# A change to a kernel

A Trainium2 kernel in raw Bass. Each change is traced through the code before it is run; then its result is given, and at the end why.

## The inputs

From the reference program:

~~~python
D_MODEL = 1024
BATCH = 1
SEQ = 1024
DEPTH = 1
DEC_BATCH = 8
DEC_SEQ = 1
PAST_LEN = 1024
PAGE_SIZE = 128
D_RNN = D_MODEL
LRU_BLOCKS = 4
LRU_BW = D_RNN // LRU_BLOCKS
CONV_W = 4
LRU_C = 8.0
NSA_HEADS = 8
NSA_KV = 2
NSA_GRP = NSA_HEADS // NSA_KV
NSA_HD = 64
CMP_STRIDE = 16
CMP_LEN = 2 * CMP_STRIDE
CMP_HID = 2 * NSA_HD
SEL_BLK = 64
TOP_N = 16
WINDOW = 512
Q_BLOCK = 128
MEM_HEADS = 4
MEM_HD = 128
N_MEM = 256
REL_BUCKETS = 32
REL_MAX_DIST = 128
D_FF = -(-8 * D_MODEL // (3 * 256)) * 256
N_BRANCH = 3
EPS = 1e-6
NEG = -1e30
FORCE_SCORE = 1e6
SPLITS = (D_RNN, D_RNN, NSA_HEADS * NSA_HD, 3 * 2 * NSA_KV * NSA_HD, 3 * NSA_HEADS, MEM_HEADS * MEM_HD, N_BRANCH * D_MODEL)
N_IN = sum(SPLITS)
kernel_name = 'griffin_nsa_memory_hybrid_step'
~~~

The reference program's inputs, by name, type and shape:

~~~text
x_prompt: float32 [1, 1024, 1024]
x_sample: float32 [8, 1, 1024]
mem_prompt: float32 [1, 256, 1024]
cache_cmp_kv: float32 [1, 80, 128, 2, 2, 64]
cache_sel_kv: float32 [1, 80, 128, 2, 2, 64]
page_table: int32 [8, 8]
cache_win_kv: float32 [1, 8, 512, 2, 2, 64]
cache_mem_kv: float32 [1, 8, 256, 2, 4, 128]
state_lru_h: float32 [1, 8, 1024]
state_conv: float32 [1, 8, 3, 1024]
rel_bias: float32 [32, 8]
norm_mix: float32 [1, 1024]
w_in: float32 [1, 1024, 6936]
conv_w: float32 [1, 4, 1024]
conv_b: float32 [1, 1024]
w_lru_a: float32 [1, 4, 256, 256]
b_lru_a: float32 [1, 1024]
w_lru_i: float32 [1, 4, 256, 256]
b_lru_i: float32 [1, 1024]
lru_lambda: float32 [1, 1024]
g_nsa_q: float32 [1, 64]
g_nsa_k: float32 [1, 3, 64]
pe_cmp_k: float32 [1, 32, 64]
w_cmp_k1: float32 [1, 2048, 128]
w_cmp_k2: float32 [1, 128, 64]
pe_cmp_v: float32 [1, 32, 64]
w_cmp_v1: float32 [1, 2048, 128]
w_cmp_v2: float32 [1, 128, 64]
norm_mem: float32 [1, 1024]
w_mem_kv: float32 [1, 1024, 1024]
g_mem_q: float32 [1, 128]
g_mem_k: float32 [1, 128]
w_up_a: float32 [1, 1024, 1024]
w_up_b: float32 [1, 512, 1024]
w_up_m: float32 [1, 512, 1024]
w_o: float32 [1, 1024, 1024]
norm_ffn: float32 [1, 1024]
w_ffn_gate: float32 [1, 1024, 2816]
w_ffn_up: float32 [1, 1024, 2816]
w_ffn_down: float32 [1, 2816, 1024]
~~~

## The kernel

This version passes the check below. Parts that the changes do not touch are left out, as marked.

~~~python
from contextlib import ExitStack
import math
import numpy as np
import concourse.bass as bass
from concourse import mybir
F32 = mybir.dt.float32
F32R = mybir.dt.float32r
I32 = mybir.dt.int32
ACT = mybir.ActivationFunctionType
ALU = mybir.AluOpType
AX = mybir.AxisListType.X
P = 128
D = 1024
KT = D // P
NP_ = 1024
NS = 8
# ... lines 17 to 20 left out
G, R, HD = 2, 4, 64
MH = 4
QT = NP_ // P
PAGES = 8
NCMP = 63
NCK = 64
WIN = 512
FFG = 11
EPS = 1e-6
NEGV = -1e30
RLEN, RMAX = 512, 360
CU = 120
# ... lines 33 to 38 stand in the diff
def sb_of(nc, ctx, tag):
    return lambda name, shape, dt=F32: ctx.enter_context(nc.sbuf_tensor(f"{tag}_{name}", shape, dt))
def ps_of(nc, ctx, tag):
    return lambda name, shape: ctx.enter_context(nc.psum_tensor(f"{tag}_{name}", shape, F32))
PHASE_SEMS = {"last": [], "now": []}
# ... lines 44 to 46 left out
    def sem(name):
        s = ctx.enter_context(nc.semaphore(f"{tag}_{name}"))
        PHASE_SEMS["now"].append(s)
        return s
# ... lines 51 to 59 left out
def front(nc, d, per, h_hi, h_lo, ahead):
    NRAW, NW, NZ = 3, 3, 4
# ... lines 62 to 81 left out
    with ExitStack() as ctx:
        sb, sem = sb_of(nc, ctx, "fr"), sem_of(nc, ctx, "fr")
# ... lines 84 to 86 left out
        raw = sb("raw", [P, NRAW, KT, P])
        w_hi = sb("w_hi", [P, NW, KT, P], F32R)
        w_lo = sb("w_lo", [P, NW, KT, P], F32R)
# ... lines 90 to 99 left out
        w_in = [sem(f"w_in{s}") for s in range(NRAW)]
# ... lines 101 to 143 left out
        def _(sp):
            clear_last(sp)
            def w_load(w):
                if w >= NRAW:
                    sp.wait_ge(wlo_done, w - NRAW + 1)
                k, u = W[w]
                sp.dma_start(raw[:, w % NRAW], (d["w_in"] if k == "t" else d["w_mem"])[u]).then_inc(w_in[w % NRAW], 16)
# ... lines 151 to 173 left out
            w_load(0)
            x_load(0)
            sp.dma_start(per["vec"][:], d["vec"]).then_inc(vec_in, 16)
            w_load(1)
            for k in range(1, KT):
                x_load(k)
                if k == 4:
                    sp.dma_start(per["ones"][:], d["ones"]).then_inc(one_in, 16)
                    w_load(2)
# ... lines 183 to 191 left out
            for n in range(NI + 2):
                if n + 3 < len(W):
                    w_load(n + 3)
                if n == 5:
                    sp.dma_start(ahead["rel"][:], d["rel"]).then_inc(ahead_in, 16)
                    sp.dma_start(ahead["hot"][:], d["hot"]).then_inc(ahead_in, 16)
                    sp.dma_start(ahead["pt"][:], d["page_table"]).then_inc(ahead_in, 16)
                    sp.dma_start(ahead["nm"][:], d["nm_kc"]).then_inc(ahead_in, 16)
                if n in (7, 9):
                    kv = (n - 7) // 2
                    sp.dma_start(ahead["w1"][:, kv], d["w_c1"][kv]).then_inc(ahead_in, 16)
# ... lines 203 to 216 left out
        def _(pool):
            def w_low(w):
                pool.wait_ge(whi_done, w + 1)
                pool.tensor_tensor(w_lo[:, w % NW], raw[:, w % NRAW], w_hi[:, w % NW].bitcast(F32),
                                   ALU.subtract).then_inc(wlo_done, 1)
            pool.memset(graw[:], 0.0).then_inc(clr_done, 1)
            w_low(0)
            w_low(1)
            w_low(2)
            pool.wait_ge(ghi_done, 1)
            pool.tensor_tensor(gw[:, :, 32:32 + GC], graw[:, :, 32:32 + GC], gw[:, :, 0:GC].bitcast(F32),
                               ALU.subtract).then_inc(glo_done, 1)
            for w in range(3, len(W)):
                w_low(w)
        @block.scalar
        def _(act):
            def w_high(w):
                act.wait_ge(w_in[w % NRAW], 16 * (w // NRAW + 1))
                if w >= NW:
                    act.wait_ge(mm_done, pos[w - NW] + 1)
                act.activation(w_hi[:, w % NW], raw[:, w % NRAW], ACT.Copy).then_inc(whi_done, 1)
            def x_high(k):
                act.wait_ge(x_in[k], 16)
                act.activation(h_hi[:, k, 0:T], x[:, k, 0:T], ACT.Identity, scale=per["vec"][:, V_MIX + k:V_MIX + k + 1])
# ... lines 241 to 262 left out
            def turned(n):
# ... lines 264 to 267 left out
                if kind(n) == "tok":
                    act.activation(o_of(n)[:, 0:NP_].rearrange("p (b n) -> p b n", b=2), bank[:, 6:8, :],
                                   ACT.Copy).then_inc(t_done, 1)
                else:
                    act.activation(o_of(n), bank[:, 6, 0:NMEM], ACT.Copy).then_inc(t_done, 1)
# ... lines 273 to 286 left out
            act.activation(gw[:], graw[:], ACT.Copy).then_inc(ghi_done, 1)
            for n in range(2):
                act.wait_ge(mm_done, n + 1)
                act.activation(z_of(n).rearrange("p (c n) -> p c n", c=NCH), acc[n][:, :, 0:CW], ACT.Copy).then_inc(raw_ev, 1)
# ... lines 291 to 306 left out
        def _(pe):
# ... lines 308 to 340 left out
            def products(n, k):
                s = n % 2
                if kind(n) == "gate":
                    for p, h in enumerate((h_hi, h_lo)):
# ... lines 345 to 350 left out
                hi, lo = (hm_hi, hm_lo) if mem else (h_hi, h_lo)
                for p, (a, h) in enumerate(((w_hi, hi), (w_hi, lo), (w_lo, hi))):
# ... lines 353 to 390 left out
        def _(dve):
# ... lines 392 to 426 left out
            for k in range(KT):
                dve.wait_ge(xhi_done, k + 1)
                dve.scalar_tensor_tensor(h_lo[:, k, 0:T], x[:, k, 0:T], per["vec"][:, V_MIX + k:V_MIX + k + 1],
                                         h_hi[:, k, 0:T].bitcast(F32), ALU.mult, ALU.subtract)
                dve.scalar_tensor_tensor(hm_lo[:, k], x[:, k, T:XC], per["vec"][:, V_MEM + k:V_MEM + k + 1],
                                         hm_hi[:, k].bitcast(F32), ALU.mult, ALU.subtract).then_inc(xlo_done, 1)
# ... lines 433 to 443 left out
            for n in range(2):
                dve.wait_ge(raw_ev, n + 1)
                dve.tensor_tensor(z_of(n), z_of(n), rstd[:, 0:T], ALU.mult).then_inc(ev_done, 1)
            for n in range(2, NI):
# ... lines 448 to 462 stand in the diff
        lo = sb("lo", [P, 2, SEQ, NCK])
        hd = sb("hd", [P, 2, SEQ, NCK])
        kc = sb("kc", [P, SEQ * NCK])
        sq = sb("sq", [P, SEQ * NCK])
        vc = zc[0:NCK].rearrange("p k n -> p (k n)")[:, 0:SEQ * P].rearrange("p (s n) -> p s n", n=P)
        ps_lo = [ps(f"lo{s}", [P, NS, NCK]) for s in range(2)]
        ps_hi = [ps(f"hi{s}", [P, NS, NCK]) for s in range(2)]
        ps_pr = [ps(f"pr{s}", [P, 8, NCK]) for s in range(2)]
        ps_o = ps("o", [P, NS * NCK])
        ps_p = ps("p", [P, 8, NCK])
# ... lines 473 to 478 stand in the diff
                                                                 sem("c_out"))
        sq_done, ms_mm, rt_done, rc_done, kc_done = sem("sq_done"), sem("ms_mm"), sem("rt_done"), sem("rc_done"), sem("kc_done")
        block = ctx.enter_context(nc.Block())
        COMBOS = [(kv, g) for kv in range(2) for g in range(2)]
        CUTS = (0, 20, 42, NS * PAGES)
        def table(h):
            flat = lo[:].rearrange("p s b c -> p (s b c)")
            return f[:, h] if h < 4 else flat[:, (h - 4) * RLEN:(h - 3) * RLEN] if h < 6 else (kc, sq)[h - 6][:, 0:RLEN]
        def table_bank(h):
            return (ps_lo[0], ps_lo[1], ps_hi[0], ps_hi[1])[h % 4][:].rearrange("p b c -> p (b c)")
        def pages(eng, part, first, last):
            with eng.Fori(first, last) as i:
                page = eng.value_load(pt[0:1, bass.ds(i, 1)], min_val=0, max_val=d["cmp_pool"].shape[0] - 1)
                eng.dma_start(pool_x[:, bass.ds(i, 1), :].rearrange("p a n -> p (a n)"),
                              d["cmp_pool"][bass.ds(page, 1)].rearrange("a p n -> p (a n)")).then_inc(pg_in[part], 16)
# ... lines 494 to 499 stand in the diff
            sp.dma_start(zc[:, 0, :], d["z"][U_CMPK][:, 0:NP_]).then_inc(zc_in, 16)
            sp.dma_start(zc[:, 1, :], d["z"][U_CMPV][:, 0:NP_]).then_inc(zc_in, 16)
            for kv in range(2):
                sp.dma_start(w2[:, kv], d["w_c2"][kv]).then_inc(w_in, 16)
            pages(sp, 0, 0, 8)
            sp.wait_ge(zr_done, 2)
            for g in range(2):
                for s in range(2):
                    sp.dma_start(cp[s * HD:(s + 1) * HD, :, g].rearrange("p k a c -> p k (a c)"),
                                 zr[g * HD:(g + 1) * HD, :, s]).then_inc(cp_in, 16)
            for h in range(8):
# ... lines 511 to 516 stand in the diff
            sp.dma_start(d["vc"], vc).then_inc(c_out, 16)
            sp.wait_ge(c_out, 32)
            sp.wait_ge(f_out, 16 * 8)
        @block.vector
        def _(dve):
# ... lines 522 to 527 left out
            for kv in range(2):
                dve.tensor_copy(zr[:, kv].rearrange("p s (a c) -> p s a c", a=8),
# ... lines 530 to 536 left out
            for n, (kv, g) in enumerate(COMBOS):
                s = n % 2
                dve.wait_ge(lo_ev, 2 * n + 2)
                dve.tensor_tensor(hd[:, s, 0:NS, 0:NCMP], lo[:, s, 0:NS, 0:NCMP], ps_hi[s][:, :, 1:NCK], ALU.add).then_inc(sum_done, 1)
                dve.tensor_tensor(hd[:, s, NS, 0:NCMP], lo[:, s, NS, 0:NCMP], ps_pr[s][:, 1, 1:NCK], ALU.add).then_inc(sum_done, 1)
                if kv == 0:
                    if g == 1:
                        dve.wait_ge(o_mm, 2)
                        dve.tensor_copy(kc[:, 0:NS * NCK], ps_o[:]).then_inc(o_ev, 1)
                        dve.tensor_copy(kc[:, NS * NCK:], ps_p[:, 0, :]).then_inc(o_ev, 1)
# ... lines 547 to 549 left out
                        dve.scalar_tensor_tensor(kc[:], kc[:], nm[:, P + 1:P + 2], sq[:], ALU.mult, ALU.mult).then_inc(kc_done, 1)
                else:
                    dve.wait_ge(o_mm, n + 1)
                    dve.tensor_copy(vc[:, 0:NS, g * HD:(g + 1) * HD], ps_o[0:NCK, :].rearrange("p (b n) -> p b n", b=NS)).then_inc(o_ev, 1)
                    dve.tensor_copy(vc[:, NS, g * HD:(g + 1) * HD], ps_p[0:NCK, 0, :]).then_inc(o_ev, 1)
                    if n == 3:
                        dve.wait_ge(o_ev, 6)
        @block.scalar
        def _(act):
            pages(act, 1, CUTS[1], CUTS[2])
            act.wait_ge(pos_done, 1)
# ... lines 561 to 566 stand in the diff
                act.activation(lo[:, s, 0:NS], ps_lo[s][:], ACT.Identity, bias=pos[:, kv:kv + 1]).then_inc(lo_ev, 1)
                act.activation(lo[:, s, NS], ps_pr[s][:, 0], ACT.Identity, bias=pos[:, kv:kv + 1]).then_inc(lo_ev, 1)
                act.wait_ge(sum_done, 2 * n + 2)
                act.activation(hd[:, s, :, 0:NCMP], hd[:, s, :, 0:NCMP], ACT.Gelu_apprx_tanh).then_inc(act_done, 1)
                if n == 1:
# ... lines 572 to 574 left out
                    act.activation(sq[:, 0:NS * NCK], ps_o[:], ACT.Sqrt, bias=nm[:, P:P + 1])
                    act.activation(sq[:, NS * NCK:], ps_p[:, 0, :], ACT.Sqrt, bias=nm[:, P:P + 1]).then_inc(rt_done, 1)
        @block.tensor
        def _(pe):
            def table_product(h):
                if h >= 4:
                    pe.wait_ge(bias_ev, h - 3)
                pe.matmul(table_bank(h), rel[:, h, :], hot[:], start=True, stop=True).then_inc(bias_mm, 1)
            for h in range(4):
                table_product(h)
            for kv, v0 in enumerate((V_PEK, V_PEV)):
                for i in range(16):
                    mm = pe.matmul(ps_p[:, 0, kv:kv + 1], w1[:, kv, i, :], per["vec"][:, v0 + i:v0 + i + 1],
# ... lines 588 to 591 left out
            pe.wait_ge(cp_in, 64)
            def samples(n):
# ... lines 594 to 597 left out
                for half, o in ((0, ps_lo[s]), (1, ps_hi[s])):
                    for a in range(8):
                        c0 = ((kv * 2 + g) * 8 + a) * 8
                        mm = pe.matmul(o[:].rearrange("p b c -> p (b c)").rearrange("p (i c) -> p i c", c=8),
                                       w1[:, kv, half * 8 + a, :], pool_x[:, :, c0:c0 + 8], start=(a == 0), stop=(a == 7))
                mm.then_inc(mm_done, 1)
            def prompt(n):
# ... lines 605 to 608 left out
                for half in range(2):
                    for a in range(8):
                        pe.matmul(ps_pr[s][:, half, :], w1[:, kv, half * 8 + a, :], cp[:, kv, g, a, :],
                                  start=(a == 0), stop=(a == 7))
            def output(n):
# ... lines 614 to 621 left out
                else:
# ... lines 623 to 626 left out
                    for b in range(NS):
                        pe.matmul(ps_o[0:NCK, b * HD:(b + 1) * HD], hd[:, s, b], w2[:, 1, :], start=True, stop=True)
                    mm = pe.matmul(ps_p[0:NCK, 0, :], hd[:, s, NS], w2[:, 1, :], start=True, stop=True)
# ... lines 630 to 633 left out
            pe.wait_ge(w_in, 32)
# ... lines 635 to 642 left out
            pe.wait_ge(sq_done, 1)
            pe.wait_ge(o_ev, 2)
            pe.matmul(ps_o[:], nm[:, 0:P], sq[:, 0:NS * NCK], start=True, stop=True)
            pe.matmul(ps_p[:, 0, :], nm[:, 0:P], sq[:, NS * NCK:], start=True, stop=True).then_inc(ms_mm, 1)
            prompt(3)
# ... lines 648 to 660 stand in the diff
    def at(J):
        b, j = J // NJ, J % NJ
        return b, b // 2, j // NH, HALF[j % NH]
    def tiles(J):
        _, qt, _, (_, br) = at(J)
# ... lines 666 to 668 left out
    def width(J):
        return NCMP if branch(J) == "cmp" else tiles(J)[1] * P
# ... lines 671 to 691 left out
    for n in range(NBLK):
# ... lines 693 to 701 left out
        assert unit_at[4 * n + 3] + 4 <= SIG[n] + 10
    q_at = {NJ * b + 8: (b + 1, 0) for b in range(NB - 1)}
    q_at.update({NJ * b + 2: (b, 1) for b in range(NB)})
    END = SIG[-1] + 19
    LAST = max(NST + 2, END)
    with ExitStack() as ctx:
        sb, ps, sem = sb_of(nc, ctx, "att"), ps_of(nc, ctx, "att"), sem_of(nc, ctx, "att")
# ... lines 709 to 733 stand in the diff
        q_raw = per["rstd"][:, T:XC].rearrange("p (g n) -> p g n", g=G)
        xc = sb("xc", [P, 2, T])
        ri = sb("ri", [P, 4, T])
        r, ig = ri[:, 0:2], ri[:, 2:4]
# ... lines 738 to 744 left out
        k_raw = [pr[:], xc[:, :, 0:NP_], ptr[:, 0, 0:G * NCK].rearrange("p (g n) -> p g n", g=G)]
# ... lines 746 to 750 left out
        f_in, f_out = [sem("f_in0"), sem("f_in1")], [sem(f"f_out{s}") for s in range(4)]
        f_hi, f_lo, f_mm, f_ev = (sem(x) for x in ("f_hi", "f_lo", "f_mm", "f_ev"))
# ... lines 753 to 774 left out
        def gate_use(n, e):
            t, which, half = e // 4, e // 2 % 2, e % 2
            return t, (wa, wi)[which], half * 512, 2 * which + t
        @block.sync
# ... lines 779 to 786 stand in the diff
                sp.wait_ge(f_ev, g + 1)
                sp.dma_start(d["z"][UNITS[u]][:, c * CW:(c + 1) * CW], zf[:, g % 4]).then_inc(f_out[g % 4], 16)
            def unit_stored(u):
                for g in range(3 * u, 3 * u + 3):
                    sp.wait_ge(f_out[g % 4], 16 * (g // 4 + 1))
            def q_load(b, s):
                if b + s:
                    sp.wait_ge(q_lo, 2 * b + s)
                src = d["zn"][2 + 2 * (b % 2) + s][:, (b // 2) * P:(b // 2 + 1) * P].rearrange("(g p) n -> p g n", g=G)
# ... lines 796 to 802 left out
            def recurrence(n, k, m):
                if k == 0:
# ... lines 805 to 809 left out
                    sp.dma_start(xp[:, :, CWD - 1:], d["z"][U_LX + 2 * n:U_LX + 2 * n + 2].rearrange("a p n -> p a n")).then_inc(xp_in, 16)
# ... lines 811 to 821 left out
                        unit_stored(u)
                    sp.wait_ge(b_done, 2 * n + 2)
                    sp.dma_start(e_[:], d["z"][U_LG + 2 * n:U_LG + 2 * n + 2].rearrange("a p n -> p a n")).then_inc(lg_in, 16)
                if m == 17:
# ... lines 826 to 833 stand in the diff
                src = keys[x]
                for half in range(2):
                    sp.dma_start(k_raw[x][half * HD:(half + 1) * HD], src.rearrange("(g p) n -> p g n", g=G)).then_inc(k_in, 16)
            sp.dma_start(near[:].rearrange("p g r n -> p (g r) n"),
                         bass.AP(d["dist"].tensor, RMAX - P, [[8 * RLEN - 1, P], [RLEN, 8], [1, 2 * P]])).then_inc(c_in, 16)
            sp.dma_start(strip, bass.AP(d["dist"].tensor, 16 * 40 - 505, [[8 * RLEN - 1, P], [RLEN, 8], [1, 384]])).then_inc(c_in, 16)
            w_load(2)
# ... lines 841 to 844 left out
            sp.dma_start(cmask[:], d["cmask"][:, 56:56 + NCMP]).then_inc(c_in, 16)
            w_load(3)
# ... lines 847 to 851 left out
            for J in range(LAST):
                b, j = J // NJ, J % NJ
                for u in range(NU):
                    if u >= 4 and unit_at[u - 4] + 2 == J or u == 4 and unit_at[0] + 2 < 0 and J == 0:
                        w_load(u)
# ... lines 857 to 880 left out
            sp.wait_ge(y_out, 32 * NBLK)
        @block.gpsimd
        def _(pool):
            pool.memset(cstrip[:, :, :, 0:24], 0.0).then_inc(m_done, 1)
# ... lines 885 to 897 stand in the diff
                    w_low(u)
            for J in range(NST):
                for u in range(2, NU):
                    if unit_at[u - 2] == J:
                        w_low(u)
# ... lines 903 to 908 left out
        def _(pe):
            def scores(J):
                b, qt, s, (g, br) = at(J)
                k0, n = tiles(J)[0], width(J)
                keys = {"sel": k_sel, "win": k_win, "cmp": k_cmp}[br]
# ... lines 914 to 922 left out
                for c in range(0, n, 512):
                    w = min(512, n - c) + (br == "cmp")
                    for p in range(2):
                        mm = pe.matmul(S[J % 2][:, c:c + w], q[:, s, p, g, :], keys[:, g, k0 * P + c:k0 * P + c + w],
# ... lines 927 to 953 left out
            def values(J):
# ... lines 955 to 959 left out
                for x in range(groups(J)):
                    vg = vgroup(J, x)
                    pe.wait_ge(s_te, tgroup[J, x] + 1)
                    for t in range(4 * x, min(4 * x + 4, nk)):
                        if br == "cmp":
                            lhs, rhs = ptr[0:NCMP, vg % 4, 0:P], v_cmp[0:NCMP, g * HD:(g + 1) * HD]
# ... lines 966 to 970 left out
            def turn(b, s):
                tg = turn_no[b, s]
                pe.wait_ge(s_te, tg - 1)
                pe.wait_ge(s_acc, NJ * b + NH * s + NH)
# ... lines 975 to 982 stand in the diff
                    k = x // 3
                    w, h = ((w_hi, h_hi), (w_hi, h_lo), (w_lo, h_hi))[x % 3]
                    mm = pe.matmul(facc[:, 0:CW], w[:, u % 2, k, :], h[:, k, c * CW:(c + 1) * CW], start=(x == 0), stop=(x == 23))
                if x0 == 18:
                    mm.then_inc(f_mm, 1)
            for tick in ticks[-1]:
                filler(tick)
            pe.wait_ge(c_in, 16 * 7)
            scores(0)
            for J in range(NST):
# ... lines 993 to 996 left out
                for tick in ticks[J]:
                    filler(tick)
# ... lines 999 to 1005 left out
            values(NST - 1)
            turn(NB - 1, 1)
            for tick in ticks[NST]:
                filler(tick)
# ... lines 1010 to 1018 stand in the diff
                act.wait_ge(s_max, J + 1)
                act.activation(pr[:, J % 2, 0:n], S[J % 2][:, 0:n], ACT.Exp, bias=nmx[:, J % 2:J % 2 + 1],
                               accum_out=rs[:, J % 2:J % 2 + 1]).then_inc(s_exp, 1)
            def copies(J):
                nk = tiles(J)[1]
                for x in range(groups(J)):
                    vg, tg = vgroup(J, x), tgroup[J, x]
                    m = min(4, nk - 4 * x) * P
                    w = NCMP if branch(J) == "cmp" else P
# ... lines 1028 to 1030 left out
                    act.activation(ptr[0:w, vg % 4, 0:m], tp[tg % 2][0:w, 0:m], ACT.Copy).then_inc(s_te, 1)
            def turned(b, s):
# ... lines 1033 to 1036 left out
                act.activation(oT[:, s], tp[tg % 2][:, 0:P], ACT.Copy).then_inc(s_te, 1)
            def gate_read(J):
# ... lines 1039 to 1043 left out
                if e < 8:
                    _, _, c, x = gate_use(n, e)
                    act.activation(ri[:, x, c:c + 512], o, ACT.Copy).then_inc(ge_done, 1)
                else:
                    act.activation(ri[:, :, NP_:T], o[:, 0:4 * NS].rearrange("p (x n) -> p x n", n=NS), ACT.Copy).then_inc(ge_done, 1)
# ... lines 1049 to 1090 left out
                    act.wait_ge(gw_done, 2 * n + t + 1)
                    act.activation(xc[:, t], xc[:, t], ACT.Tanh, scale=GC * GA).then_inc(gt_done, 1)
            def q_high(b, s):
                act.wait_ge(q_in, 32 * (2 * b + s + 1))
                if b:
# ... lines 1096 to 1103 stand in the diff
                act.activation(keys[:], k_raw[x], ACT.Copy).then_inc(k_hi, 1)
            for u in range(2, NU):
                if unit_at[u - 2] == -1:
                    w_high(u)
            probs(0)
# ... lines 1109 to 1132 left out
        def _(dve):
# ... lines 1134 to 1163 left out
            def evict(g):
# ... lines 1165 to 1167 left out
                dve.wait_ge(f_mm, g + 1)
                dve.tensor_tensor(zf[:, g % 4], facc[:, 0:CW], per["rstd"][:, c * CW:(c + 1) * CW],
                                  ALU.mult).then_inc(f_ev, 1)
            def maxima(J):
                b, qt, s, (g, br) = at(J)
                x, n, rr = S[J % 2], width(J), 2 * (b % 2) + s
                if J % NH == 0:
                    gt = per["gate"][:, qt, :].rearrange("p (g r c) -> p g r c", g=G, r=R)
# ... lines 1176 to 1186 left out
                dve.tensor_reduce(nmx[:, J % 2:J % 2 + 1], x[:, 0:n], AX, ALU.max, negate=True).then_inc(s_max, 1)
            def masked(J):
                _, qt, _, (_, br) = at(J)
                if br == "cmp" and qt == 0:
                    pm = pr[:, J % 2, 0:NCMP]
                    dve.wait_ge(s_exp, J + 1)
                    dve.tensor_tensor(pm, pm, cmask[:], ALU.mult).then_inc(s_pm, 1)
            def coefficient(J):
# ... lines 1195 to 1198 left out
                if br == "cmp" and qt == 0:
                    dve.wait_ge(s_pm, J // 3 + 1)
                    chain(dve.tensor_reduce(v, pr[:, J % 2, 0:NCMP], AX, ALU.add))
# ... lines 1202 to 1268 left out
            for x, keys in enumerate((k_sel, k_win, k_cmp)):
                dve.wait_ge(k_hi, x + 1)
                dve.tensor_tensor(keys[HD:], k_raw[x][HD:], keys[HD:].bitcast(F32), ALU.subtract).then_inc(k_lo, 1)
# ... lines 1272 to 1299 left out
def memory_and_samples(nc, d, per, up):
    x_hi, x_lo, raw, w_hi, w_lo, z = up
# ... lines 1302 to 1313 left out
    assert done == 12 * (KT - 1)
# ... lines 1315 to 1324 left out
    with ExitStack() as ctx:
        sb, sem = sb_of(nc, ctx, "sam"), sem_of(nc, ctx, "sam")
# ... lines 1327 to 1337 left out
        pt = sb("pt", [1, NS * PAGES], I32)
        qs = sb("qs", [P, R, NS])
        qb = sb("qb", [P, NS, RW])
        kn = sb("kn", [P, NS, 2 + NCK])
        vnew = sb("vnew", [1, NS, 2, P])
        vc = sb("vc", [NCK, NS, P])
# ... lines 1344 to 1350 left out
        lc = sb("lc", [RW, NCK])
        sc = sb("sc", [RW, 16])
        sel = sb("sel", [RW, 4, NB])
        keep = sb("keep", [RW, NCK])
# ... lines 1355 to 1371 left out
        xu_hi, xu_lo, f_hi, f_lo, f_mm, f_ev = (sem(x) for x in ("xu_hi", "xu_lo", "f_hi", "f_lo", "f_mm", "f_ev"))
# ... lines 1373 to 1385 left out
        def place(kind, b):
            i = ITEMS.index((kind, b - b % 2 if kind in ("kw", "vw") else b))
            landed = 16 * sum(PAGES if ITEMS[x][0] in ("ks", "vs") else 2 if ITEMS[x][0] in ("kw", "vw") else 1
# ... lines 1389 to 1393 left out
        def ring_load(eng, i):
# ... lines 1395 to 1400 left out
            if kind in ("ks", "vs"):
# ... lines 1402 to 1404 left out
                with eng.Fori(0, PAGES) as x:
                    page = eng.value_load(pt[0:1, bass.ds(x + b * PAGES, 1)], min_val=0, max_val=src.shape[0] - 1)
# ... lines 1407 to 1421 left out
        def _(sp):
            clear_last(sp)
            def constants(b):
                if b == 0:
# ... lines 1426 to 1428 left out
                    sp.dma_start(kn[:, :, 2:], d["kcT"][:, 0:NS * NCK].rearrange("p (b c) -> p b c", b=NS)).then_inc(c_in, 16)
# ... lines 1430 to 1434 left out
                sp.dma_start(b_far[b * 8:(b + 1) * 8, :],
                             bass.AP(dist, RMAX - P, [[RLEN, 8], [1, P + 1]])).then_inc(b_in, 16)
                sp.dma_start(b_cmp[b * 8:(b + 1) * 8, :],
                             bass.AP(dist, 16 * 40 - 633, [[RLEN, 8], [16, 23]]), allow_slow_non_contiguous=True).then_inc(b_in, 16)
# ... lines 1439 to 1444 left out
            sp.dma_start(pt[:], d["page_table"]).then_inc(pt_in, 16)
# ... lines 1446 to 1465 left out
        def _(pool):
            pool.wait_ge(m_in, 32)
            ring_load(pool, 1)
            for k in range(KT):
                pool.wait_ge(xu_hi, k + 1)
                pool.tensor_tensor(x_lo[:, k], z[:, k], x_hi[:, k].bitcast(F32), ALU.subtract).then_inc(xu_lo, 1)
# ... lines 1472 to 1474 left out
        def _(pe):
            def filler(p):
                for tick in ticks[p]:
                    u, c, g, x0 = tick // 12, tick // 4 % 3, tick // 4, 6 * (tick % 4)
                    if tick % 12 == 0:
                        pe.wait_ge(f_lo, u + 1)
# ... lines 1481 to 1489 left out
                    if x0 == 18:
                        mm.then_inc(f_mm, 1)
# ... lines 1492 to 1517 left out
            def sample_scores(b):
# ... lines 1519 to 1524 left out
                pe.matmul(S3[0:RW, 0:2 + NCK], lhs, kn[:, b, :], start=st, stop=sp_).then_inc(k_mm, 1)
            def memory_scores(b):
                keys = landed("km", b)
# ... lines 1528 to 1580 left out
            pe.matmul(S5[0:RW, 0:NCMP], grp[:], lc[:, 0:NCMP], start=True, stop=True).then_inc(tp_done, 1)
# ... lines 1582 to 1617 left out
        def _(act):
# ... lines 1619 to 1625 left out
            def turned(j):
# ... lines 1627 to 1629 left out
                act.activation(ptr[:, j % 2], tp[j % 2][:, 0:NMEM], ACT.Copy).then_inc(s_te, 1)
            def output(j):
# ... lines 1632 to 1635 left out
                act.activation(oT[:, m % 2, h], O[j % 2][:, 0:P], ACT.Copy).then_inc(s_oe, 1)
            def w_load(u):
                if u >= 2:
                    act.wait_ge(f_lo, u - 1)
                src = d["w_up"][2 * u] if u < KT else d["w_up"][2 * (u - KT) + 1]
                act.dma_start(raw[:, u % 2], src).then_inc(u_in[u % 2], 16)
            def w_high(u):
                act.wait_ge(u_in[u % 2], 16 * (u // 2 + 1))
                if u >= 2:
                    act.wait_ge(f_mm, 3 * (u - 1))
                act.activation(w_hi[:, u % 2], raw[:, u % 2], ACT.Copy).then_inc(f_hi, 1)
            def x_high(k):
                act.wait_ge(x_in[k], 16)
                act.activation(x_hi[:, k], z[:, k], ACT.Copy).then_inc(xu_hi, 1)
# ... lines 1650 to 1686 left out
            act.activation(lc[:, 0:NCMP], lc[:, 0:NCMP], ACT.Exp, bias=sc[:, 0:1], accum_out=sc[:, 1:2]).then_inc(e_done, 1)
# ... lines 1688 to 1703 left out
        def _(dve):
# ... lines 1705 to 1709 left out
            def w_low(u):
                dve.wait_ge(f_hi, u + 1)
                dve.tensor_tensor(w_lo[:, u % 2], raw[:, u % 2], w_hi[:, u % 2].bitcast(F32), ALU.subtract).then_inc(f_lo, 1)
            def evict(p):
                for g in chunks[p]:
# ... lines 1715 to 1717 left out
                    dve.wait_ge(f_mm, g + 1)
# ... lines 1719 to 1771 left out
            dve.tensor_reduce(sc[:, 0:1], lc[:, 0:NCMP], AX, ALU.max, negate=True).then_inc(a_done, 1)
# ... lines 1773 to 1780 left out
            dve.tensor_scalar(lc[:, 0:NCMP], lc[:, 0:NCMP], sc[:, 6:7], None, ALU.mult).then_inc(g_mm, 1)
# ... lines 1782 to 1820 left out
            dve.tensor_copy(pT[0:NCMP, 12], S7[0:NCMP, 4 * RW:5 * RW]).then_inc(te_done, 1)
# ... lines 1822 to 1847 left out
def tail(nc, d, per, up):
# ... lines 1849 to 1855 left out
    xa_hi, xa_lo, raw, w_hi, w_lo, z, w_sum = up
    with ExitStack() as ctx:
        sb, sem = sb_of(nc, ctx, "tl"), sem_of(nc, ctx, "tl")
# ... lines 1859 to 1975 left out
        def _(sp):
            clear_last(sp)
            def w_load(u):
                src = d["w_up"][2 * u + 1] if u < U_O else d["w_o"][u - U_O] if u < U_F else d["w_ff"][u - U_F]
                if 3 <= u < U_F + 2:
                    sp.wait_ge(wlo_done, u - 1)
                elif u >= U_F + 2:
                    v = u - U_F
                    if v < 8:
                        sp.wait_ge(flo, 2 * v - 2)
                    else:
                        i, x = v // 6, v % 6
                        n = 2 * (i - 1)
                        if x < 2:
                            sp.wait_ge(flo, NC0 + NC * (i - 1) - 2 + 2 * x)
                        else:
                            n += x // 2 - 1
                            if x % 2 == 0:
                                sp.wait_ge(flo, first_of(n) + 2)
                                sp.wait_ge(s_done, sums_no(n, 5))
                            else:
                                sp.wait_ge(flo, first_of(n) + NPR)
                sp.dma_start(raw[:, u % 2], src).then_inc(wr_in[u % 2], 16)
# ... lines 1999 to 2039 left out
        def _(act):
            def w_part(u):
# ... lines 2042 to 2046 left out
                act.activation(w_hi[:, u % 2], raw[:, u % 2], ACT.Copy).then_inc(whi_done, 1)
            def x_part(k):
                slot, landed, n = place(k)
                act.wait_ge(landed, n)
                act.activation(x_hi[:, k], slot, ACT.Copy).then_inc(xhi_done, 1)
# ... lines 2052 to 2055 left out
            def m_part(k):
                act.wait_ge(add_done, 2 * k + 2)
                act.activation(m_hi[:, k], z[:, k], ACT.Copy).then_inc(mhi_done, 1)
# ... lines 2059 to 2087 left out
            def vt_high(q):
                act.wait_ge(t_done, q + 1)
                act.activation(t_cols(xa_hi, q, None), tt, ACT.Copy).then_inc(vt_hi, 1)
            def vl_high(half):
                act.wait_ge(t_done, 4)
                act.wait_ge(d_mm, 8 * (half + 1))
                act.activation(t_cols(xa_hi, 3, half), tt[:, 2 * half * HT:2 * (half + 1) * HT], ACT.Copy).then_inc(vl_hi, 1)
# ... lines 2095 to 2100 left out
            def w_high(c):
                if c >= NC0 + NC * (FFG - 1):
                    return
                what, i, n, r = kind(c)
                if what == "pair" and r in (4, 5):
                    act.wait_ge(s_done, sums_no(n, r))
                else:
                    slot_free(act, c)
                    if what == "pair" and r in (2, 3):
                        sums_ready(act, n)
                    else:
                        raw_in(act, c, False)
                act.activation(fw_hi[:, c % 4], w_source(c), ACT.Copy).then_inc(fhi, 1)
# ... lines 2114 to 2118 left out
            def a_high_one(j):
                act.wait_ge(gu_ev, 2 * j + 2)
                act.activation(a_one[j][0], g, ACT.Copy).then_inc(ahi_done, 1)
            def copy_p1(n):
# ... lines 2123 to 2125 left out
                act.activation(halves(gate_up(n)[0]), acc_of(n, 0), ACT.Copy).then_inc(pev_a, 1)
            def copy_u2(n):
# ... lines 2128 to 2130 left out
                act.activation(halves(gate_up(n)[1]), acc_of(n, 2), ACT.Copy).then_inc(pev_a, 1)
            def copy_p5(n):
# ... lines 2133 to 2135 left out
                act.activation(halves(gate_up(n)[3]), acc_of(n, 3), ACT.Copy).then_inc(pev_a, 1)
# ... lines 2137 to 2146 left out
            def a_high(n):
# ... lines 2148 to 2152 left out
                act.activation(a_hi[j], tmp[:, 3 + j], ACT.Copy).then_inc(ahi_done, 1)
# ... lines 2154 to 2223 left out
        def _(pool):
            pchains = [0]
            def w_part(u):
                pool.wait_ge(whi_done, u + 1)
                pool.tensor_tensor(w_lo[:, u % 2], raw[:, u % 2], w_hi[:, u % 2].bitcast(F32), ALU.subtract).then_inc(wlo_done, 1)
            def m_part(k):
                pool.wait_ge(mhi_done, k + 1)
                pool.tensor_tensor(m_lo[:, k], z[:, k], m_hi[:, k].bitcast(F32), ALU.subtract).then_inc(mlo_pool, 1)
# ... lines 2232 to 2238 left out
            def vl_low(half):
                pool.wait_ge(vl_hi, half + 1)
                pool.tensor_tensor(t_cols(xa_lo, 3, half), tt[:, 2 * half * HT:2 * (half + 1) * HT], t_cols(xa_hi, 3, half).bitcast(F32),
                                   ALU.subtract).then_inc(vl_lo, 1)
            def w_low(c):
                if c >= NC0 + NC * (FFG - 1):
                    return
                pool.wait_ge(fhi, c + 1)
                pool.tensor_tensor(fw_lo[:, c % 4], w_source(c), fw_hi[:, c % 4].bitcast(F32), ALU.subtract).then_inc(flo, 1)
            def sums_two(n):
# ... lines 2249 to 2256 left out
                pool.tensor_tensor(s2, s1, block_of(0, 0), ALU.subtract).then_inc(ps_done, 1)
# ... lines 2258 to 2262 left out
            def a_low_one(j):
                pool.wait_ge(ahi_done, j + 1)
                pool.tensor_tensor(a_one[j][1], g, a_one[j][0].bitcast(F32), ALU.subtract).then_inc(alo_done, 1)
# ... lines 2266 to 2277 left out
            def a_low(n):
                j = n % 2
                pool.wait_ge(ahi_done, 2 + n + 1)
                pool.tensor_tensor(a_lo[j], tmp[:, 3 + j], a_hi[j].bitcast(F32), ALU.subtract).then_inc(alo_done, 1)
# ... lines 2282 to 2328 left out
            w_low(NC0 + 1)
            w_low(NC0 + 2)
            w_low(NC0 + 3)
            vl_low(1)
            for i in range(1, FFG):
                pair(2 * i - 2)
                pair(2 * i - 1)
                for c in range(4):
                    w_low(NC0 + NC * i + c)
# ... lines 2338 to 2340 left out
        def _(pe):
            def triple(a, s, k, hi, lo, x0, first, last):
                for n, (wt, x) in enumerate(((w_hi, hi), (w_hi, lo), (w_lo, hi))):
                    for c in range(NCH):
                        mm = pe.matmul(a[:, c, 0:CW], wt[:, s, k, :], x[:, x0, c * CW:(c + 1) * CW],
                                       start=first and n == 0, stop=last and n == 2)
                return mm
            G = 0
# ... lines 2349 to 2351 left out
            for u in range(U_O):
                for k0 in (0, 4):
                    pe.wait_ge(wlo_done, u + 1)
                    if G == 1:
                        pe.wait_ge(r_ev, 1)
                    elif G >= 2:
                        pe.wait_ge(ev_done, G - 1)
                    for k in range(k0, k0 + 4):
                        if u == 0:
                            pe.wait_ge(xlo_done, k + 1)
                        mm = triple(acc[G % 2], u % 2, k, x_hi, x_lo, k, k == k0, k == k0 + 3)
                    mm.then_inc(mm_done, 1)
                    G += 1
            for m in range(KT):
                pe.wait_ge(wlo_done, U_O + m + 1)
                pe.wait_ge(ev_done, G - 1)
                for k in range(KT):
                    if m == 0:
                        split_ready(pe, k)
                    mm = triple(acc[G % 2], m % 2, k, m_hi, m_lo, k, k == 0, k == KT - 1)
                mm.then_inc(mm_done, 1)
                G += 1
# ... lines 2374 to 2475 left out
        def _(dve):
# ... lines 2477 to 2481 left out
            def x_part(k):
                dve.wait_ge(xhi_done, k + 1)
                dve.tensor_tensor(x_lo[:, k], place(k)[0], x_hi[:, k].bitcast(F32), ALU.subtract).then_inc(xlo_done, 1)
            def m_part(k):
                dve.wait_ge(mhi_done, k + 1)
                dve.tensor_tensor(m_lo[:, k], z[:, k], m_hi[:, k].bitcast(F32), ALU.subtract).then_inc(mlo_dve, 1)
# ... lines 2488 to 2517 left out
            def x_low(m):
                dve.wait_ge(fx_hi, m + 1)
                dve.scalar_tensor_tensor(x_tile(x_lo, m), halves(h[:, m]), per["vec"][:, V_FFN + m:V_FFN + m + 1],
                                         x_tile(x_hi, m).bitcast(F32), ALU.mult, ALU.subtract).then_inc(fx_lo, 1)
            def differences(q):
# ... lines 2523 to 2525 left out
                dve.scalar_tensor_tensor(t1, h[:, 2 * q, 0:HT], nvec[:, 2 * q:2 * q + 1], b12, ALU.mult, ALU.subtract).then_inc(ch, 1)
# ... lines 2527 to 2530 left out
                chain(dve.scalar_tensor_tensor(t2, h[:, 2 * q + 1, HT:], v, t1, ALU.mult, ALU.subtract))
                dve.scalar_tensor_tensor(b12, h[:, 2 * q + 1, 0:HT], v, t2, ALU.mult, ALU.subtract).then_inc(t_done, 1)
            def vt_low(q):
                dve.wait_ge(vt_hi, q + 1)
                dve.tensor_tensor(t_cols(xa_lo, q, None), tt, t_cols(xa_hi, q, None).bitcast(F32), ALU.subtract).then_inc(vt_lo, 1)
# ... lines 2536 to 2544 left out
            def sums_two(n):
# ... lines 2546 to 2548 left out
                dve.tensor_tensor(s2, s1, block_of(0, 0), ALU.subtract).then_inc(ds_done, 1)
            def sum_s3(n):
# ... lines 2551 to 2553 left out
                dve.tensor_tensor(fw_sum[:, c % 4], block_of(0, 0), block_of(1, 0), ALU.subtract).then_inc(s_done, 1)
            def sum_s4(n):
# ... lines 2556 to 2558 left out
                dve.tensor_tensor(fw_sum[:, c % 4], block_of(0, 1), s2, ALU.subtract).then_inc(s_done, 1)
# ... lines 2560 to 2618 left out
def program(nc, d):
# ... lines 2620 to 2631 left out
    d["dist"] = scratch("dist", [P, 8, RLEN])
    d["kcT"] = scratch("kcT", [P, (NS + 1) * NCK])
    d["vc"] = scratch("vc", [NCK, NS + 1, P])
    with ExitStack() as ctx:
        sb = sb_of(nc, ctx, "per")
        per = {"ident": sb("ident", [P, P]), "ones": sb("ones", [P, P]), "vec": sb("vec", [P, NV]), "eps": sb("eps", [P, 1]),
               "gate": sb("gate", [P, QT, 24]),
               "soft": [ctx.enter_context(nc.semaphore(f"soft{n}")) for n in range(31)]}
        with ExitStack() as part:
# ... lines 2641 to 2653 stand in the diff
            w_hi = sbu("w_hi", [P, 2, KT, P], F32R)
            with ExitStack() as view:
                w_sum = sb_of(nc, view, "up")("w_sum", [P, 2, KT, P])
            w_lo = sbu("w_lo", [P, 2, KT, P], F32R)
            up = x_hi, x_lo, raw, w_hi, w_lo, sbu("z", [P, KT, T])
# ... lines 2659 to 2664 left out
def _constants():
    f = np.float32
    hot = np.zeros((33, RLEN), f)
    for i in range(RLEN):
        dist = RMAX - i
        if dist < 0:
            hot[32, i] = NEGV
        else:
            hot[_bucket(dist), i] += 1
            hot[31, i] -= 1
# ... lines 2675 to 2679 left out
    return {
        "ident": np.eye(P, dtype=f), "ones": one, "hot": hot,
# ... lines 2682 to 2685 left out
        "cmask": (qi >= 16 * (ui - 56) + 31).astype(f),
# ... lines 2687 to 2689 left out
def _layout(x):
# ... lines 2691 to 2694 left out
    def units(w, cols=None):
# ... lines 2696 to 2699 left out
    w_in = x["w_in"][0]
# ... lines 2701 to 2708 left out
    ua, ub, um = units(x["w_up_a"][0]), units(x["w_up_b"][0][order]), units(x["w_up_m"][0])
    ubm = np.concatenate([ub, um], 2)
    w_up = np.concatenate([np.stack([ua, ubm], 1).reshape(16, P, KT, P), zero])
    gu = np.stack([units(x["w_ffn_gate"][0]), units(x["w_ffn_up"][0])], 1).reshape(FFG, 4, P, KT, P)
# ... lines 2713 to 2723 left out
    out = {
# ... lines 2725 to 2727 left out
        "w_in": np.concatenate([units(w_in, np.concatenate(cols)), zero]), "w_mem": units(x["w_mem_kv"][0]),
        "w_ng": w_in[:, 3328:3352].reshape(KT, P, 24).transpose(1, 0, 2),
# ... lines 2730 to 2732 left out
        "rel": np.concatenate([np.repeat(x["rel_bias"][:, :, None], P, 2), np.ones((1, 8, P), np.float32)]),
# ... lines 2734 to 2746 left out
        "page_table": x["page_table"].reshape(1, NS * PAGES),
        "w_up": w_up, "w_o": units(x["w_o"][0]), "w_ff": w_ff,
# ... lines 2749 to 2753 left out
def kernel(**inputs):
# ... lines 2755 to 2767 left out
    kv = got["kvT"].reshape(3, 2, P, T).transpose(0, 3, 1, 2).reshape(3, T, 2, G, HD)
# ... lines 2769 to 2772 left out
    res = (y[None, :NP_], y[NP_:, None], kv[0][None, None, :NP_], kv[0][None, NP_:, None],
           kv[1][None, None, :NP_], kv[1][None, NP_:, None], kv[2][None, None, NP_ - WIN:NP_],
           got["win_out"].reshape(1, NS, WIN, 2, G, HD), mem[None, None], h[None, 0:1], h[None, 1:], cv[None, None], cvs[None])
    return tuple(np.ascontiguousarray(a) for a in res)
~~~

## The check

Each version is built for the chip and then run in the instruction-level simulator with its race detector on. The run must end, and the outputs must be finite and agree with the reference within bounds. A version can fail by a data race, a semaphore race, a deadlock, NaN or inf, wrong values, a read of memory that it has not written, or a refusal by the build. The simulator fills memory that was never written with NaN and refuses most reads of bytes that still belong to an earlier tile.

## Change 1, to the kernel above

~~~diff
--- before.py
+++ after.py
@@ -33,6 +33,7 @@
 U_CMPK, U_CMPV, U_SELV, U_WINV, U_SELK, U_WINK, U_Q, U_MQ, U_LX, U_LG, U_MG = 0, 1, 2, 3, 4, 5, 6, 10, 14, 22, 30
 NU_IN = 54
 NHN = 10
+FIRST_UNITS = (U_LX, U_LX + 1)
 FRONT_UNITS = (0, 1, 2, 3, 4, 5, 6, 7, 8, 9, 10, 11, 12, 13)
 V_MIX, V_MEM, V_FFN, V_GMK, V_PEK, V_PEV, NV = 0, 8, 16, 24, 25, 41, 57
 L_CW, L_CB, L_BA, L_BI, L_LAM, NL = 0, 4, 5, 6, 7, 8
@@ -448,15 +449,16 @@
                 evict(n)
                 if n > 2 and kind(n - 1) in ("norm", "mnorm"):
                     head_norm(n - 1)
-def compress(nc, d, per, ahead):
+def compress(nc, d, per, ahead, first):
     rel, hot, w1, nm, pt = (ahead[x] for x in ("rel", "hot", "w1", "nm", "pt"))
     SEQ = NS + 1
     with ExitStack() as ctx:
         sb, ps, sem = sb_of(nc, ctx, "cmp"), ps_of(nc, ctx, "cmp"), sem_of(nc, ctx, "cmp")
+        zr = sb("zr", [P, 2, 2, 8 * NCK])
         f = sb("f", [P, 4, RLEN])
+        sb("first_end", [P, 512])
         pool_x = sb("pool_x", [P, NS * PAGES, 256])
         zc = sb("zc", [P, 2, NP_])
-        zr = sb("zr", [P, 2, 2, 8 * NCK])
         cp = sb("cp", [P, 2, 2, 8, NCK])
         w2 = sb("w2", [P, 2, HD])
         pos = sb("pos", [P, 2])
@@ -473,6 +475,7 @@
         pg_in, zc_in, zr_done, cp_in, pos_mm, pos_done = ([sem("pg_in0"), sem("pg_in1"), per["soft"][0]], sem("zc_in"), sem("zr_done"),
                                                           sem("cp_in"), sem("pos_mm"), sem("pos_done"))
         w_in = sem("w_in")
+        next_in, next_hi, next_lo = sem("next_in"), sem("next_hi"), sem("next_lo")
         bias_mm, bias_ev, f_out = sem("bias_mm"), sem("bias_ev"), sem("f_out")
         mm_done, lo_ev, sum_done, act_done, o_mm, o_ev, z_done, c_out = (sem("mm_done"), sem("lo_ev"), sem("sum_done"),
                                                                  sem("act_done"), sem("o_mm"), sem("o_ev"), sem("z_done"),
@@ -494,6 +497,10 @@
         @block.gpsimd
         def _(pool):
             pages(pool, 2, CUTS[2], CUTS[3])
+            for u in range(2):
+                pool.wait_ge(next_hi, u + 1)
+                pool.tensor_tensor(first["lo"][:, u], first["raw"][:, u], first["hi"][:, u].bitcast(F32),
+                                   ALU.subtract).then_inc(next_lo, 1)
         @block.sync
         def _(sp):
             clear_last(sp)
@@ -511,6 +518,9 @@
                 sp.wait_ge(bias_ev, h + 1)
                 sp.dma_start(d["dist"][:, h, :], table(h)).then_inc(f_out, 16)
             pages(sp, 0, 8, CUTS[1])
+            sp.wait_ge(cp_in, 64)
+            for u in range(2):
+                sp.dma_start(first["raw"][:, u], d["w_in"][FIRST_UNITS[u]]).then_inc(next_in, 16)
             sp.wait_ge(kc_done, 1)
             sp.dma_start(d["kcT"], kc[:]).then_inc(c_out, 16)
             sp.wait_ge(o_ev, 6)
@@ -561,6 +571,9 @@
             act.wait_ge(f_out, 16 * 8)
             for n, (kv, g) in enumerate(COMBOS):
                 s = n % 2
+                if n < 2:
+                    act.wait_ge(next_in, 32)
+                    act.activation(first["hi"][:, n], first["raw"][:, n], ACT.Copy).then_inc(next_hi, 1)
                 act.wait_ge(mm_done, n + 1)
                 if n >= 2:
                     act.wait_ge(sum_done, 2 * (n - 1))
@@ -648,13 +661,15 @@
             samples(3)
             output(2)
             output(3)
-def attention_and_recurrence(nc, d, per, h_hi, h_lo):
+            pe.wait_ge(next_lo, 2)
+def attention_and_recurrence(nc, d, per, h_hi, h_lo, first):
     NJ, NH, NB, CWD, NBLK = 12, 6, 2 * QT, 4, 4
     NST = NB * NJ
     HALF = [(g, br) for g in range(G) for br in ("sel", "win", "cmp")]
     UNITS = [U_LX + 2 * (n // 4) + n % 4 if n % 4 < 2 else U_LG + 2 * (n // 4) + n % 4 - 2 for n in range(4 * NBLK)]
     UNITS += list(range(U_MG, NU_IN))
     NU = len(UNITS)
+    assert tuple(UNITS[:2]) == FIRST_UNITS
     PRE = 24
     GC, GA = math.sqrt(2 / math.pi), 0.044715
     TICKS = ((4,),) * 3 + ((2, 2, 2, 1, 1) * 4 + (2,) * 4,) * (QT - 3)
@@ -709,25 +724,24 @@
         k_sel = sb("k_sel", [P, G, NP_], F32R)
         k_win = sb("k_win", [P, G, NP_], F32R)
         k_cmp = sb("k_cmp", [P, G, NCK], F32R)
+        cmask = sb("cmask", [P, NCMP])
+        nmx = sb("nmx", [P, 2])
+        sb("units", [P, 3, 2, KT, P])
+        raw, w_hi, w_lo = first["raw"], first["hi"], first["lo"]
         v_sel = sb("v_sel", [P, QT, P])
         v_win = sb("v_win", [P, QT, P])
         v_cmp = sb("v_cmp", [NCK, P])
         near = sb("near", [P, G, R, 2 * P])
         wmask = sb("wmask", [P, P])
         cstrip = sb("cstrip", [P, G, R, CU - 40])
-        cmask = sb("cmask", [P, NCMP])
         q = sb("q", [P, 2, 2, G, P], F32R)
         pr = sb("pr", [P, 2, NP_])
         ptr = sb("ptr", [P, 4, 4 * P])
         gsl = sb("gsl", [P, 2, G, 3])
-        nmx = sb("nmx", [P, 2])
         rs = sb("rs", [P, 2])
         cf = sb("cf", [P, 2, 2])
         oacc = sb("oacc", [P, 2, P])
         oT = sb("oT", [P, 2, P])
-        raw = sb("raw", [P, 2, KT, P])
-        w_hi = sb("w_hi", [P, 2, KT, P], F32R)
-        w_lo = sb("w_lo", [P, 2, KT, P], F32R)
         zf = sb("zf", [P, 4, CW])
         xp = sb("xp", [P, 2, CWD - 1 + T])
         a = xp[:, :, CWD - 1:]
@@ -779,8 +793,8 @@
         def _(sp):
             clear_last(sp)
             def w_load(u):
-                if u >= 2:
-                    sp.wait_ge(f_lo, u - 1)
+                if u >= 4:
+                    sp.wait_ge(f_lo, u - 3)
                 sp.dma_start(raw[:, u % 2], d["w_in"][UNITS[u]]).then_inc(f_in[u % 2], 16)
             def z_store(g):
                 u, c = g // 3, g % 3
@@ -826,8 +840,6 @@
                     sp.wait_ge(y_done, 2 * n + 2)
                     sp.dma_start(rows("o_lru", n), ig).then_inc(y_out, 16)
                     sp.dma_start(rows("hT", n), r[:, :, NP_ - 1:T]).then_inc(y_out, 16)
-            w_load(0)
-            w_load(1)
             q_load(0, 0)
             keys = (d["zn"][0][:, 0:NP_], d["zn"][1][:, 0:NP_], d["kcT"][:, NS * NCK:])
             for x in (2, 0, 1):
@@ -885,13 +897,11 @@
             pool.memset(cstrip[:, :, :, 24:], NEGV).then_inc(m_done, 1)
             pool.memset(xp[:, :, 0:CWD - 1], 0.0).then_inc(m_done, 1)
             def w_low(u):
-                pool.wait_ge(f_hi, u + 1)
+                pool.wait_ge(f_hi, u - 1)
                 pool.tensor_tensor(w_lo[:, u % 2], raw[:, u % 2], w_hi[:, u % 2].bitcast(F32), ALU.subtract).then_inc(f_lo, 1)
             def q_low(b, s):
                 pool.wait_ge(q_hi, 2 * b + s + 1)
                 pool.tensor_tensor(q[:, s, 1], q_raw, q[:, s, 0].bitcast(F32), ALU.subtract).then_inc(q_lo, 1)
-            w_low(0)
-            w_low(1)
             q_low(0, 0)
             for u in range(2, NU):
                 if unit_at[u - 2] == -1:
@@ -975,8 +985,8 @@
                 pe.transpose(tp[tg % 2][:, 0:P], oacc[:, s], per["ident"][:]).then_inc(s_tp, 1)
             def filler(tick):
                 u, c, g, x0 = tick // 12, tick // 4 % 3, tick // 4, 6 * (tick % 4)
-                if tick % 12 == 0:
-                    pe.wait_ge(f_lo, u + 1)
+                if tick % 12 == 0 and u >= 2:
+                    pe.wait_ge(f_lo, u - 1)
                 if x0 == 0 and g:
                     pe.wait_ge(f_ev, g)
                 for x in range(x0, x0 + 6):
@@ -1010,9 +1020,8 @@
         @block.scalar
         def _(act):
             def w_high(u):
-                act.wait_ge(f_in[u % 2], 16 * (u // 2 + 1))
-                if u >= 2:
-                    act.wait_ge(f_mm, 3 * (u - 1))
+                act.wait_ge(f_in[u % 2], 16 * (u // 2))
+                act.wait_ge(f_mm, 3 * (u - 1))
                 act.activation(w_hi[:, u % 2], raw[:, u % 2], ACT.Copy).then_inc(f_hi, 1)
             def probs(J):
                 n = width(J)
@@ -1096,8 +1105,6 @@
                     act.wait_ge(s_mm, NJ * (b - 1) + NH * s + NH)
                 act.activation(q[:, s, 0], q_raw, ACT.Copy).then_inc(q_hi, 1)
             act.wait_ge(m_done, 3)
-            w_high(0)
-            w_high(1)
             q_high(0, 0)
             act.wait_ge(k_in, 16 * 6)
             for x, keys in enumerate((k_sel, k_win, k_cmp)):
@@ -2641,13 +2648,18 @@
             sbh = sb_of(nc, part, "h")
             h_hi, h_lo = sbh("hi", [P, KT, T], F32R), sbh("lo", [P, KT, T], F32R)
             per["rstd"] = sbh("rstd", [P, XC])
+            with ExitStack() as view:
+                sbv = sb_of(nc, view, "next")
+                sbv("keys", [P, 2 * G * NP_ + G * NCK + 72])
+                first = {"raw": sbv("raw", [P, 2, KT, P]), "hi": sbv("w_hi", [P, 2, KT, P], F32R),
+                         "lo": sbv("w_lo", [P, 2, KT, P], F32R)}
             with ExitStack() as early:
                 sbe = sb_of(nc, early, "ahead")
-                ahead = {"rel": sbe("rel", [33, 8, P]), "hot": sbe("hot", [33, RLEN]), "w1": sbe("w1", [P, 2, 16, P]),
-                         "nm": sbe("nm", [P, P + 2]), "pt": sbe("pt", [1, NS * PAGES], I32)}
+                ahead = {"w1": sbe("w1", [P, 2, 16, P]), "nm": sbe("nm", [P, P + 2]), "pt": sbe("pt", [1, NS * PAGES], I32),
+                         "rel": sbe("rel", [33, 8, P]), "hot": sbe("hot", [33, RLEN])}
                 front(nc, d, per, h_hi, h_lo, ahead)
-                compress(nc, d, per, ahead)
-            attention_and_recurrence(nc, d, per, h_hi, h_lo)
+                compress(nc, d, per, ahead, first)
+            attention_and_recurrence(nc, d, per, h_hi, h_lo, first)
         with ExitStack() as part:
             sbu = sb_of(nc, part, "up")
             x_hi, x_lo, raw = sbu("x_hi", [P, KT, T], F32R), sbu("x_lo", [P, KT, T], F32R), sbu("raw", [P, 2, KT, P])
~~~

### Trace

1. Hunks in order.
- `FIRST_UNITS = (U_LX, U_LX + 1)`: constant, 14 and 15.
- `compress`: new argument `first`; `zr` is moved to the front; an unused 2 KiB tensor `first_end` goes after `f`.
- Semaphores `next_in`, `next_hi`, `next_lo` are added.
- Pool: two subtractions into `first["lo"]` after its pages.
- SP: `wait_ge(cp_in, 64)` and two loads into `first["raw"]`.
- ScalarE: for n < 2, a copy into `first["hi"]`.
- PE: a closing `wait_ge(next_lo, 2)`.
- Attention: an assert on `UNITS[:2]`; `cmask` and `nmx` move up; a placeholder `units`; `raw, w_hi, w_lo` become the `first` views.
- Attention: loads, highs and lows for units 0 and 1 are removed; the `f_in`, `f_hi`, `f_lo` counts are shifted; `f_mm` counts stay.
- `program`: the `next` view, and `ahead` reordered to w1, nm, pt, rel, hot.

2. Do the three layouts over the base after `rstd` agree? Take 32-byte padding.
- View: `keys` is 2·2·1024 + 2·64 + 72 = 4296 floats, 17184 bytes. Then raw, hi and lo follow at 8192 bytes each.
- `ahead`: w1 16384, nm 130 floats = 520, padded to 544, pt 256. Sum 17184, so `rel` starts where raw starts.
- Attention: k_sel 8192, k_win 8192, k_cmp 512, cmask 252 padded to 256, nmx 8 padded to 32. Sum 17184, so `units` starts where raw starts, and 3·2·8·128 floats is 24576 bytes, exactly raw, hi and lo.
The odd 72 in `keys` is 64 + 8 floats, the padded cmask and nmx. The three bases agree. With 64-byte padding all three become 17216 and agree as well.

3. What lies over raw, hi and lo in `compress`? Offsets in floats from raw: rel 0 to 1024, hot to 1536, zr (2·2·512 = 2048) to 3584, f (4·512 = 2048) to 5632, first_end to 6144. Then pool_x begins.
So raw (0 to 2048) covers rel, hot and the first 512 of zr. hi (2048 to 4096) covers the rest of zr and `f[:, 0]`. lo (4096 to 6144) covers `f[:, 1:4]` and first_end. That explains `first_end`: without it pool_x would begin inside lo.

4. Are rel and hot dead when SP loads raw? PE reads both in `table_product(h)`, h = 0 to 7. SP passes `sp.wait_ge(bias_ev, h + 1)` up to 8 before its new lines, and an eviction of table 7 follows `bias_mm` of table 7. The lines that increment `bias_ev` are left out, but the store of `table(h)` rests on that same order. Both tables have been consumed by then.

5. Is zr dead? The printed reader is the four `cp` DMAs, each `then_inc(cp_in, 16)`; the full count is 4·16 = 64, and SP waits for 64. The Trainium skill's DMA page says that only the full increment means that all data of a DMA has landed; here 64 requires every one of the four. DVE wrote zr before `zr_done`, which SP awaited at 2. Nothing printed reads zr later.

6. Is f dead when hi and lo are written? `act.wait_ge(f_out, 16 * 8)` stands before the COMBOS loop, so all eight table stores have finished, hence `f[:, 0]` is free for hi. ScalarE also waits `next_in` 32, two loads of 16 with no others on that semaphore, so neither can stand in for the other. That wait carries SP's cp_in order to ScalarE, covering the zr part. Pool waits `next_hi` at 1 and 2, and thereby inherits both orders for lo. The lo write for u = 0 covers f columns whose stores also finished before `next_hi` rose.

7. Can the new waits form a cycle? ScalarE at n = 0 needs `next_in` 32. SP issues those loads after its pages, bias_ev 8 and cp_in 64. None of these needs the ScalarE loop: SP's f_out stores come earlier on its queue. Pool needs only next_hi; PE's last wait needs only Pool. DVE waits on lo_ev, later on ScalarE. SP's `kc_done` wait comes after the loads. No cycle.

8. Are the operands legal? ScalarE Copy from F32 SBUF to F32R SBUF, Pool tensor_tensor on SBUF with a bitcast: no PSUM operand on Pool. `d["w_in"][14]` is [P, KT, P], matching `raw[:, u]`. `UNITS` for n = 0, 1 yields 14 and 15, so the assert holds.

9. Space in `compress`, in bytes, since it is tight.
per: 512 + 512 + 256 + 32 + 768 = 2080. h: T = 1032, so 2·33024 = 66048; rstd 1288·4 = 5152. ahead: 17184 + 4096 + 2048 = 23328. Running total 96608.
cmp: zr 8192, f 8192, first_end 2048, pool_x 65536, zc 8192, cp 8192, w2 512, pos 32, lo 4608, hd 4608, kc 2304, sq 2304 = 114720.
Total 211328 against about 212,800: about 1,500 bytes remain. Attention's total is unchanged, since `cmask` and `nmx` are only moved and `units` takes as many bytes as raw, w_hi and w_lo did. It fits.

10. Phase boundary: does SP's `w_load(2)` overwrite `raw[:, 0]` after Pool has read it? For u = 2 there is no f_lo wait now. Pool's read ends before `next_lo` 2, which PE awaits as its last instruction in compress. `clear_last(sp)` at the next phase's start presumes that every engine has left the former block. With PE's wait ahead of that, Pool's completion, and the hi copies through next_hi, precede the new phase. The boundary code itself is left out. All three new semaphores have awaited final values, so their clearing is ordered too.

11. Attention counts. `w_low(2)` is the first to raise f_lo, to 1; generally w_low(v) gives v − 1.
- `w_load(4)`: f_lo ≥ 1, which is w_low(2), the reader of the same slot. `w_load(5)`: 2, w_low(3). A last u: u − 3 is w_low(u − 2).
- `w_high(2)`: f_in[0] ≥ 16·1, and w_load(2) is its first load. u = 3: f_in[1] ≥ 16. u = 4: 32.
- f_mm ≥ 3(u − 1): for u = 2, 3 groups, unit 0 consumed. PE still counts groups from 0, so this is unshifted.
- `w_low(2)`: f_hi ≥ 1, from w_high(2).
- filler for u = 2: f_lo ≥ 1. For u = 0, 1 no wait; hi and lo were made in compress and PE saw next_lo 2.
Left-out lines using these semaphores cannot be checked.

12. Do removed waits leave something uncovered? PE's first filler used to be held by f_lo; now it starts at once with `h_hi`, `h_lo`, `w_hi`, `w_lo`, all from earlier phases, and `facc`. Compress's PSUM readers end before DVE's `o_ev` 6 and the `sum_done`/`lo_ev` pairs. ScalarE's `m_done` wait and Pool's memsets stay. cmask and nmx now lie over w1, nm and pt, whose readers are in the closed block; writes to them come in this phase.

13. Weighing. No fault was found. The riskiest access is the load of `first["raw"]` over live rel, hot and zr, closed by `sp.wait_ge(cp_in, 64)` behind the bias_ev loop; next is the unwaited `w_load(2)`, closed at the phase boundary. The layouts match to the byte. The forecast is a pass, with remaining doubt in the left-out boundary code and the margin of about 1,500 bytes.

Verdict before the run: it passes the check (chance of passing: 86 in 100).

### Result

The version passed the check.

## Why change 1 passed

A near version read memory that it had not written, or went out of bounds:

~~~text
RuntimeError: Attempt to read data for sbuf tensor att_w_hi (id: 54) accessed memory that's potentially conflicting with
  - next_w_hi (line 41, 
~~~

From that version to this one:

~~~diff
--- before.py
+++ after.py
@@ -663,5 +663,5 @@
             output(3)
             pe.wait_ge(next_lo, 2)
-def attention_and_recurrence(nc, d, per, h_hi, h_lo):
+def attention_and_recurrence(nc, d, per, h_hi, h_lo, first):
     NJ, NH, NB, CWD, NBLK = 12, 6, 2 * QT, 4, 4
     NST = NB * NJ
@@ -727,7 +727,6 @@
         cmask = sb("cmask", [P, NCMP])
         nmx = sb("nmx", [P, 2])
-        raw = sb("raw", [P, 2, KT, P])
-        w_hi = sb("w_hi", [P, 2, KT, P], F32R)
-        w_lo = sb("w_lo", [P, 2, KT, P], F32R)
+        sb("units", [P, 3, 2, KT, P])
+        raw, w_hi, w_lo = first["raw"], first["hi"], first["lo"]
         v_sel = sb("v_sel", [P, QT, P])
         v_win = sb("v_win", [P, QT, P])
@@ -2661,5 +2660,5 @@
                 front(nc, d, per, h_hi, h_lo, ahead)
                 compress(nc, d, per, ahead, first)
-            attention_and_recurrence(nc, d, per, h_hi, h_lo)
+            attention_and_recurrence(nc, d, per, h_hi, h_lo, first)
         with ExitStack() as part:
             sbu = sb_of(nc, part, "up")
~~~

The easiest break is the name under which attention reads units 0 and 1. `compress` writes them through `first["raw"]`, `first["hi"]` and `first["lo"]`, created as the `next` tensors. Attention binds `raw, w_hi, w_lo = first["raw"], first["hi"], first["lo"]`, so PE's `w[:, u % 2, k, :]` reads the names that were written.

`sb("units", [P, 3, 2, KT, P])` reserves the same 24576 bytes, so no other attention tensor lands on them. No printed line accesses it. It coincides because k_sel, k_win, k_cmp, cmask and nmx take 17184 bytes at 32-byte padding, as `keys` does.

The near version instead created `w_hi = sb("w_hi", ...)` in attention. Units 0 and 1 no longer have `w_high` or `w_low` there, so a read of `att_w_hi` met bytes last written as `next_w_hi`. The reader is likely PE's first filler matmul; the message names only the tensors. The deciding rule comes from the message and the check: most reads through one tensor of bytes that still belong to another are refused, and this one was. That the addresses were equal comes from the sum above, as the message prints none. In the kernel before change 1, `w_high(0)` and `w_high(1)` wrote `att_w_hi` first.

Lifetimes hold through the `bias_ev` loop, `sp.wait_ge(cp_in, 64)`, `act.wait_ge(next_in, 32)`, `act.wait_ge(f_out, 16 * 8)` and the phase boundary. The near version on a chip: not run.

The trace in hindsight. Steps 2, 3, 5 and 6 close the addresses and the lifetimes, and step 10 closes the phase boundary as far as the printed lines reach. The name rule shown by the near run was never tested as a question: step 1 records that the three names "become the `first` views" and step 11 that hi and lo were made in compress, without saying that a fresh tensor at those addresses would be refused.

Step 12 is false in "cmask and nmx now lie over w1, nm and pt": w1's 16384 bytes lie under k_sel and k_win; cmask, at 16896 to 17152, lies over the end of nm and over pt, and nmx over pt alone.

Steps 4, 7, 10 and 11 rest partly on left-out lines; step 9 takes XC as 1288, which is not printed. The pass settles the fit and the boundary for the simulator.

To carry over. When a phase prepares data in place for a later one, check that the later phase reads through the very tensor that was written, as well as that the addresses match and that a placeholder reserves the bytes.
